# A change to a kernel

A Trainium2 kernel in raw Bass. Each change is traced through the code before it is run; then its result is given, and at the end why.

## The inputs

From the reference program:

~~~python
D_MODEL = 1024
BATCH = 1
SEQ = 256
DEPTH = 2
DEC_BATCH = 8
DEC_SEQ = 1
PAST_LEN = 1024
PAGE_SIZE = 128
N_A_LAYERS = DEPTH // 2
N_B_LAYERS = DEPTH - N_A_LAYERS
D_PLE = 256
D_FF = 2816
EPS = 1e-6
SSM_EXPAND = 2
D_INNER = SSM_EXPAND * D_MODEL
SSM_HEAD_DIM = 64
SSM_HEADS = D_INNER // SSM_HEAD_DIM
SSM_GROUPS = 8
HEADS_PER_GROUP = SSM_HEADS // SSM_GROUPS
D_STATE = 128
CONV_W = 4
CONV_DIM = D_INNER + 2 * SSM_GROUPS * D_STATE
SSD_CHUNK = 128
ATT_HEAD_DIM = 64
ATT_HEADS = D_MODEL // ATT_HEAD_DIM
ATT_KV_HEADS = 4
ATT_GROUP = ATT_HEADS // ATT_KV_HEADS
WINDOW = 128
Q_BLOCK = 128
ROPE_THETA = 10000.0
kernel_name = "yoco_mamba2_swa_sink_macaron_decoder_step"
F32 = jnp.float32
~~~

The reference program's inputs, by name, type and shape:

~~~text
x_prompt: float32 [1, 256, 1024]
x_sample: float32 [8, 1, 1024]
state_ssm: float32 [1, 8, 32, 64, 128]
state_conv: float32 [1, 8, 3, 4096]
cache_k: float32 [8, 128, 4, 64]
cache_v: float32 [8, 128, 4, 64]
p_prompt: float32 [2, 1, 256, 256]
p_sample: float32 [2, 8, 1, 256]
ffn1_norm: float32 [2, 1024]
ffn1_wi: float32 [2, 1024, 5632]
ffn1_wo: float32 [2, 2816, 1024]
mix_norm: float32 [2, 1024]
ffn2_norm: float32 [2, 1024]
ffn2_wi: float32 [2, 1024, 5632]
ffn2_wo: float32 [2, 2816, 1024]
ple_norm: float32 [2, 1024]
ple_gate: float32 [2, 1024, 1024]
ple_proj: float32 [2, 256, 1024]
ssm_in: float32 [1, 1024, 6176]
ssm_conv_w: float32 [1, 4, 4096]
ssm_conv_b: float32 [1, 4096]
ssm_dt_bias: float32 [1, 32]
ssm_a_log: float32 [1, 32]
ssm_d: float32 [1, 32]
ssm_norm: float32 [1, 2048]
ssm_out: float32 [1, 2048, 1024]
kv_norm: float32 [1024]
w_kv: float32 [1024, 512]
k_norm: float32 [64]
w_q: float32 [1, 1024, 1024]
q_norm: float32 [1, 64]
attn_sinks: float32 [1, 16]
w_o: float32 [1, 1024, 1024]
~~~

## The kernel

This version passes the check below. Parts that the changes do not touch are left out, as marked.

~~~python
from contextlib import ExitStack
import numpy as np
import concourse.bass as bass
from concourse import mybir
F32 = mybir.dt.float32
F32R = mybir.dt.float32r
ACT = mybir.ActivationFunctionType
ALU = mybir.AluOpType
AX = mybir.AxisListType
P = 128
D = 1024
KT = D // P
# ... lines 13 to 16 left out
EPS = 1e-6
# ... lines 18 to 31 left out
U0 = {}
for _name, _n in STAGES:
    U0[_name] = sum(n for _, n in STAGES[:len(U0)])
A0, _a = {}, 0
for _name, _n in STAGES:
    A0[_name] = _a
    if not (_name[:3] in ("f1o", "f2o") or _name in ("sout", "o")):
        _a += 4 * _n if _name[:2] == "pp" else _n
A0["end"] = _a
BSTAGE = {"f1o0": 0, "sout": 1, "f2o0": 2, "f1o1": 3, "o": 4, "f2o1": 5}
NORM = {"f1i0": 0, "sin": 1, "f2i0": 2, "pg0": 3, "f1i1": 4, "q": 5, "f2i1": 6, "pg1": 7}
POOLED = ["sin", "f2i0", "pg0", "f1i1", "q", "f2i1", "pg1"]
XREADY = {"f1i0": 0, "sin": 8, "f2i0": 16, "pg0": 24, "f1i1": 32, "q": 40, "f2i1": 48, "pg1": 56}
HREADY = {"f1o0": 0, "sout": FT, "f2o0": FT + XT, "f1o1": 2 * FT + XT, "o": 3 * FT + XT, "f2o1": 3 * FT + XT + 8}
C_ID, C_TRI, C_ONE, C_BLK, C_ROT, C_COS, C_SIN, C_MASK = 0, 128, 256, 384, 512, 640, 640 + N, 640 + 2 * N
C_IND, C_SEL = C_MASK + 384, C_MASK + 388
C_EPS = C_SEL + G
C_WIN = C_EPS + 1
C_EPQ = C_WIN + 38
C_SGN = C_EPQ + 1
NC_ = C_SGN + 1
G_F1, G_MIX, G_F2, G_PLE, G_KV = 0, 16, 32, 48, 64
V_CW, V_CB, V_D, V_NG, V_ALOG, V_DTB, V_KN, V_QN, V_SINKD, V_SINK = 72, 200, 232, 248, 264, 265, 266, 267, 268, 269
V_QS = 269 + AH
NV = V_QS + 1
DT_STEPS = 10
ATANH = (0.14006083166778943, 0.14000885871391391, 0.20010764547514603, 0.33333208128558084)
Z_FIRST = [0, 1, 2]
Z_AFTER = {0: [3, 4], 1: [5], 2: [6], 3: [7], 4: [8], 5: [9], 6: [10], 7: [11, 12, 13, 14, 15]}
SIN = [("dt", 0)] + [("z", _t) for _t in Z_FIRST]
for _g in range(G):
    SIN += [("conv", 4 * _g + _k) for _k in range(4)] + [("z", _t) for _t in Z_AFTER[_g]]
CONV_TILE = [t_ for _g in range(G) for t_ in (16 + _g, 24 + _g, 2 * _g, 2 * _g + 1)]
LAST_CONV = [SIN.index(("conv", 4 * _g + 3)) for _g in range(G)]
PRE_AT = 7
CHUNK_AT = [14, 17, 21, 25, 30, 35, 41, 46]
DEC_CONV_AT = [e_ + 1 for e_ in LAST_CONV]
DEC_SILU_AT = [e_ + 2 for e_ in LAST_CONV]
DEC_PROD_AT = [14] + [e_ + 3 for e_ in LAST_CONV[1:]]
DEC_AT = [16, 19, 23, 27, 32, 37, 43, 46]
GATE_AT = [19, 22, 26, 30, 36, 46, 48, 50]
NORM_AT = [t_ + 1 for t_ in GATE_AT]
SUMS_AT = [t_ + (g_ in (1, 3, 4)) for g_, t_ in enumerate(NORM_AT)]
ROOT_AT = [SUMS_AT[3], NORM_AT[7]]
APPLY_AT = 43
SLOTS = ROOT_AT[1] + 1
SPREAD_AT = [7, 8]
H0_BUF = [0, 1, 2, 0, 1, 2, 1, 1]
H0_FIRST = {9: 1, 13: 2}
H0_NEXT = {0: 3, 1: 4, 2: 5, 4: 6, 6: 7}
def sin_bank(j):
    return j if j < 4 else j + 1 if j < 7 else (j + 1) % 2
def h0_turn(g):
    return H0_BUF[:g + 1].count(H0_BUF[g])
def late_unit(n):
    if n < 17:
        return U0["f2i0"] + 10 + 2 * n
    if n < 40:
        return U0["pp0"] + n - 17
    return U0["f1i1"] + 4 + 5 * (n - 40) // 3
PAIRS = 8
Q_ROUNDS = [U0["q"] // RING, (U0["q"] + 6 + PAIRS) // RING + 1]
# ... lines 94 to 100 stand in the diff
    return base + j + 4 * i, (base + j) // RING + i, (base + j) % RING
def trunk_kernel(nc, weights, xT, g1, pT, cst, vec, convst, ssm0, kcT, vc_in, ck, cv,
                 y_out, ssm_p, conv_t, kv_p, ssm_s, conv_h, k_old, v_old, kv_new):
    dtx_rows = nc.dram_tensor("dtx_rows", (G, SEQS * 256), F32, kind="Internal").ap()
    stat_rows = nc.dram_tensor("stat_rows", (G, N), F32, kind="Internal").ap()
    with ExitStack() as ctx:
        def sb(name, shape, dt=F32):
            return ctx.enter_context(nc.sbuf_tensor(name, shape, dt))
        def sem(name):
            return ctx.enter_context(nc.semaphore(name))
        raw = sb("raw", [P, RING, UNIT])
        whi = sb("whi", [P, RING, UNIT], F32R)
        wlo = sb("wlo", [P, RING, UNIT], F32R)
        x = sb("x", [P, KT, N])
        xh = sb("xh", [P, KT, N], F32R)
        xl = sb("xl", [P, KT, N], F32R)
        sq = sb("sq", [P, KT * N])
        with nc.sbuf_tensor("under", [P, 2 * FT * N], F32) as under:
            h0buf = [under[:, o:o + 2048] for o in (0, 8 * N, 22 * N)]
            xraw = under[:, 16 * N:16 * N + 4 * 268].rearrange("p (k n) -> p k n", k=4)
            cbb = [under[:, 16 * N + 1072 + 256 * b:16 * N + 1328 + 256 * b] for b in range(2)]
            ones0, eps0, gain0 = under[:, 43 * N:43 * N + P], under[:, 43 * N + P:43 * N + P + 1], under[:, 43 * N + 132:43 * N + 132 + KT]
            isc = under[:, 40 * N:40 * N + 256]
            crow = under[:, 40 * N + 256:40 * N + 512]
            c_pad = [under[:, 40 * N + 512 + 258 * b:40 * N + 770 + 258 * b] for b in range(2)]
            late_b5 = under[:, 36 * N:36 * N + 2048]
            probs = [under[:, 8 * N + 768 * b:8 * N + 768 * b + 768].rearrange("p (b n) -> p b n", b=2) for b in range(2)]
            spread_q = under[:, 30 * N:35 * N]
            q_swap, sin_q = [under[:, (41 + b) * N:(42 + b) * N] for b in range(2)], under[:, 43 * N:44 * N]
            probs_t = [under[:, 8 * N + 1536 + 768 * b:8 * N + 2304 + 768 * b].rearrange("p (b n) -> p b n", b=2) for b in range(2)]
        hh = sb("hh", [P, FT, N], F32R)
        hl = sb("hl", [P, FT, N], F32R)
        xact = sb("xact", [P, CT, N])
        with nc.sbuf_tensor("xh2", [P, KT, N], F32R) as xh2, nc.sbuf_tensor("xl2", [P, KT, N], F32R) as xl2:
            pass
        zs = sb("zs", [P, XT, N])
        ph = sb("ph", [P, 2, N], F32R)
        pl = sb("pl", [P, 2, N], F32R)
        gu = sb("gu", [P, 4, N])
        rstd = sb("rstd", [P, N])
        cs = sb("cs", [P, NC_])
        vs = sb("vs", [P, NV])
        avec = sb("avec", [P, 1])
        gsq = sb("gsq", [P, 2, N])
        small = sb("small", [P, 1024])
        bank = [ctx.enter_context(nc.psum_tensor(f"bank{b}", [P, 512], F32)) for b in range(4)]
        scores_ = ctx.enter_context(nc.psum_tensor("bank45", [P, 2, 512], F32))
        bank += [scores_[:, 0, :], scores_[:, 1, :]]
        turned = ctx.enter_context(nc.psum_tensor("bank67", [P, 2, 512], F32))
        bank += [turned[:, 0, :], turned[:, 1, :]]
        ident, tri, ones = cs[:, C_ID:C_ID + P], cs[:, C_TRI:C_TRI + P], cs[:, C_ONE:C_ONE + P]
        eps = cs[:, C_EPS:C_EPS + 1]
        blk, rot = cs[:, C_BLK:C_BLK + P], cs[:, C_ROT:C_ROT + P]
        cosT, sinT, mask = cs[:, C_COS:C_COS + N], cs[:, C_SIN:C_SIN + N], cs[:, C_MASK:C_MASK + 384]
        sq3 = sq[:, :].rearrange("p (k n) -> p k n", k=KT)
        raw_landed = [sem(f"raw_landed{s}") for s in range(RING)]
        hi_ready = sem("hi_ready")
        lo_ready = sem("lo_ready")
        unit_used = sem("unit_used")
        a_free = sem("a_free")
        b_done = sem("b_done")
        b_free = sem("b_free")
        xh_ready = sem("xh_ready")
        xl_ready = sem("xl_ready")
        sq_ready = sem("sq_ready")
        sq_pair = sem("sq_pair")
        sums_done = sem("sums_done")
        std_ready = sem("std_ready")
        silu_done = sem("silu_done")
        h_ready = sem("h_ready")
        hh_ready = sem("hh_ready")
        hl_ready = sem("hl_ready")
        w_init = sem("w_init")
        gain_landed = sem("gain_landed")
        x_pair = [sem(f"x_pair{h}") for h in range(4)]
        half_landed = [sem(f"half_landed{s}") for s in range(2)]
# ... lines 177 to 183 stand in the diff
        ph_ready = sem("ph_ready")
        pl_ready = sem("pl_ready")
        pj_done = sem("pj_done")
        sig_done = sem("sig_done")
        dve_step = sem("dve_step")
        pool_step = sem("pool_step")
        stored = sem("stored")
        x_final = sem("x_final")
        conv_first = sem("conv_first")
        conv_sum = sem("conv_sum")
        conv_act = sem("conv_act")
        dt_d_step = sem("dt_d_step")
        dt_a_step = sem("dt_a_step")
        dec_sum = sem("dec_sum")
        dec_act = sem("dec_act")
        dec_pad = sem("dec_pad")
        pre_p = sem("pre_p")
        pre_d = sem("pre_d")
        pre_a = sem("pre_a")
        pre_const = sem("pre_const")
        hist_ready = sem("hist_ready")
        tail_copied = sem("tail_copied")
        dec_prod = sem("dec_prod")
        dec_copied = sem("dec_copied")
        dec_sel = sem("dec_sel")
        dec_read = sem("dec_read")
        dec_y = sem("dec_y")
        dtx_tr = sem("dtx_tr")
        dtx_row = sem("dtx_row")
        dtx_out = sem("dtx_out")
        h0_landed = [sem(f"h0_landed{b}") for b in range(3)]
        h0_used = sem("h0_used")
        ssd_in = sem("ssd_in")
        ssd_diff = sem("ssd_diff")
        ssd_sel = sem("ssd_sel")
        ssd_read = sem("ssd_read")
        ssd_exp = sem("ssd_exp")
        mask_set = sem("mask_set")
        ssd_mm = sem("ssd_mm")
        ssd_cb = sem("ssd_cb")
        ssd_part = sem("ssd_part")
        ssd_carry = sem("ssd_carry")
        ssd_isc = sem("ssd_isc")
        ssd_tr = sem("ssd_tr")
        ssd_y = sem("ssd_y")
        tok_ready = sem("tok_ready")
        z_silu = sem("z_silu")
        gated = sem("gated")
        gated_sq = sem("gated_sq")
        gated_pair = sem("gated_pair")
        gated_sum = sem("gated_sum")
        gated_std = sem("gated_std")
        stat_ready = sem("stat_ready")
        stat_out = sem("stat_out")
        stat_in = sem("stat_in")
        gn_ready = sem("gn_ready")
        st_out = [sem("st_out0"), sem("st_out1")]
        conv_out = sem("conv_out")
        late_a_in = [sem("late_a_in0"), sem("late_a_in1")]
        late_b_in = [sem("late_b_in0"), sem("late_b_in1")]
        late_scaled = sem("late_scaled")
        late_outer = sem("late_outer")
# ... lines 246 to 351 left out
        def link(eng, step, count, ins):
            count[0] += 1
            ins.then_inc(step, 1)
            eng.wait_ge(step, count[0])
        @block.sync
        def _(sp):
            sp.dma_start(gain0, g1).then_inc(gain_landed, 16)
            for h in range(4):
                sp.dma_start(x[:, 2 * h:2 * h + 2, :], xT[:, 2 * h:2 * h + 2, :]).then_inc(x_pair[h], 16)
# ... lines 361 to 371 left out
                    sp.dma_start(cs[:, :], cst).then_inc(init, 16)
                    sp.dma_start(convs, convst).then_inc(init, 16)
                    sp.dma_start(vs[:, :], vec).then_inc(w_init, 16)
            def load_rounds(first, last):
                with sp.Fori(first, last) as i:
                    for s in range(RING):
                        sp.wait_ge(lo_ready, i * RING + (s - RING + 1))
                        sp.dma_start(raw[:, s, :], weights[bass.ds(i * RING + s, 1)].rearrange("u p n -> p (u n)")).then_inc(raw_landed[s], 16)
            def swap_query(t):
                sp.wait_ge(a_free, A0["q"] + t + 1 + 4)
                if t >= 4:
                    sp.wait_ge(q_sin, t - 1)
                for b in range(4):
                    to, fr = 32 * b, 32 * (b ^ 1)
                    sp.dma_start(q_swap[t % 2][to:to + 32, :], qf[fr:fr + 32, t, :]).then_inc(q_swapped[t % 2], 16)
            load_rounds(2, Q_ROUNDS[0])
            for u in range(Q_ROUNDS[0] * RING, Q_ROUNDS[1] * RING):
                if u - 6 - U0["q"] in range(2, PAIRS):
                    swap_query(u - 6 - U0["q"])
                sp.wait_ge(lo_ready, u - RING + 1)
                sp.dma_start(raw[:, u % RING, :], weights[u]).then_inc(raw_landed[u % RING], 16)
            load_rounds(Q_ROUNDS[1], NU // RING)
            for u in range(NU // RING * RING, NU):
                sp.wait_ge(lo_ready, u - RING + 1)
                sp.dma_start(raw[:, u % RING, :], weights[u]).then_inc(raw_landed[u % RING], 16)
            for m in range(KT):
                sp.wait_ge(x_final, KT + m + 1)
                if m < KT - 1:
                    sp.dma_start(y_out[:, m, :], x[:, m, :]).then_inc(stored, 16)
                else:
                    sp.dma_start(y_out[:, m, 0:N // 2], x[:, m, 0:N // 2]).then_inc(stored, 16)
                    sp.wait_ge(x_final, KT + m + 2)
                    sp.dma_start(y_out[:, m, N // 2:N], x[:, m, N // 2:N]).then_inc(stored, 16)
            sp.wait_ge(stored, 16 * KT + 16)
        @block.tensor
        def _(pe):
            pe.sem_inc(unit_used, RING)
            def warm_up():
                pe.wait_ge(warm_ready, 1)
                for _ in range(WARM):
                    pe.matmul(bank[7][:, 0:N], hh[:, 0, 0:P], hh[:, 0, :], start=True, stop=True)
            def split_products(out, w, tile, rh, rl, start, stop):
                c = slice(tile * P, tile * P + P)
                pe.matmul(out, whi[:, w, c], rh, start=start, stop=False)
                pe.matmul(out, whi[:, w, c], rl, start=False, stop=False)
                return pe.matmul(out, wlo[:, w, c], rh, start=False, stop=stop)
            def unit_a(stage, i, j, b_wait=None, x_wait=False, rh=xh, rl=xl, kv_wait=False, banks=4):
                u, _, s = unit(U0[stage], i, j)
                out = bank[(A0[stage] + j) % banks]
                pe.wait_ge(lo_ready, u + 1)
                pe.wait_ge(a_free, A0[stage] + j + 4 * i + 5 - banks)
                if b_wait is not None:
                    pe.wait_ge(b_free, 8 * b_wait + (A0[stage] + j) % 4 + 1)
                for k in range(KT):
                    if x_wait:
                        pe.wait_ge(xl_ready, XREADY[stage] + k + 1)
                    if kv_wait:
                        pe.wait_ge(kvl_ready, k + 1)
                    mm = split_products(out[:, 0:N], s, k, rh[:, k, :], rl[:, k, :], k == 0, k == KT - 1)
                mm.then_inc(unit_used, 1)
            def sums(stage, b_wait=None):
                if stage == "sin":
# ... lines 434 to 439 stand in the diff
                    pe.wait_ge(b_free, 8 * b_wait + 5)
                if stage == "q":
                    for c in range(2):
                        mm = pe.matmul(bank[4][:, c:c + 1], sq3[:, 0, 128 * c:128 * c + 128], cs[:, C_EPQ:C_EPQ + 1], start=True, stop=True)
                    mm.then_inc(sums_done, 1)
                    return
                pe.matmul(bank[4][:, 0:N], ones0 if stage == "f1i0" else ones, sq3[:, 0, :], start=True, stop=True).then_inc(sums_done, 1)
            def unit_pair(stage, b_wait, sums_inside=True, rh=xh, rl=xl):
                u = U0[stage]
                banks_ = [(A0[stage] + j) % 4 for j in range(2)] if stage not in ("sin", "q") else [0, 1]
                for j in range(2):
                    pe.wait_ge(a_free, A0[stage] + j + 1)
                    if b_wait is not None:
                        pe.wait_ge(b_free, 8 * b_wait + banks_[j] + 1)
                pe.wait_ge(lo_ready, u + 2)
                if stage == "f1i1":
                    tile = lambda k: slice(k * P, k * P + P)
                    for k in range(KT):
                        pe.wait_ge(xh_ready, XREADY[stage] + k + 1)
                        for j in range(2):
                            for w in (whi, wlo):
                                pe.matmul(bank[banks_[j]][:, 0:N], w[:, (u + j) % RING, tile(k)], rh[:, k, :], start=k == 0 and w is whi, stop=False)
                    for k in range(KT):
                        pe.wait_ge(xl_ready, XREADY[stage] + k + 1)
                        for j in range(2):
                            mm = pe.matmul(bank[banks_[j]][:, 0:N], whi[:, (u + j) % RING, tile(k)], rl[:, k, :], start=False, stop=k == KT - 1)
                    mm.then_inc(unit_used, 2)
                    return
                for k in range(KT):
                    if sums_inside and k == KT - 1:
                        sums(stage, b_wait)
                    pe.wait_ge(xl_ready, XREADY[stage] + k + 1)
                    for j in range(2):
                        mm = split_products(bank[banks_[j]][:, 0:N], (u + j) % RING, k, rh[:, k, :], rl[:, k, :], k == 0, k == KT - 1)
                mm.then_inc(unit_used, 2)
            def first_units(stage, b_wait, rh=xh, rl=xl):
                if stage == "f1i0":
                    pe.wait_ge(a_free, A0[stage] + 2)
                    for h in range(KT // 2):
                        for j in range(2):
                            if h == 0:
                                pe.wait_ge(first_lo, j + 1)
                            if h == KT // 4:
                                pe.wait_ge(lo_ready, j + 1)
                            for k in (2 * h, 2 * h + 1):
                                pe.wait_ge(xl_ready, XREADY[stage] + k + 1)
                                mm = split_products(bank[j][:, 0:N], j, k, rh[:, k, :], rl[:, k, :], k == 0, k == KT - 1)
                    mm.then_inc(unit_used, 2)
                    unit_a(stage, 0, 2)
                    sums(stage)
                    unit_a(stage, 0, 3)
                    return
                unit_pair(stage, b_wait, stage != "f1i1", rh, rl)
                if stage == "f1i1":
                    sums(stage)
                for j in (2, 3):
                    unit_a(stage, 0, j, b_wait, rh=rh, rl=rl)
            def first_units_p(stage, b_wait):
                unit_pair(stage, b_wait)
                for j in range(2, KT):
                    unit_a(stage, 0, j)
            def query_unit(t, tiles=range(KT)):
# ... lines 502 to 525 left out
            def turn(t):
# ... lines 527 to 540 left out
                for c in range(2):
                    mm = pe.matmul(bank[2][:, 264 + 2 * c:266 + 2 * c], sq3[:, t, 128 * c:128 * c + 128], blk[:, 0:P:64], start=True, stop=True)
# ... lines 543 to 926 left out
        def _(act):
            steps = [0]
# ... lines 929 to 959 left out
            def square_x(m):
                act.activation(sq3[:, m, :], x[:, m, :], ACT.Square).then_inc(sq_ready, 1)
# ... lines 962 to 971 left out
            def root(stage):
                act.wait_ge(sums_done, NORM[stage] + 1)
                act.activation(rstd[:, :], bank[4][:, 0:N], ACT.Sqrt, scale=1.0 / D, bias=eps0 if stage == "f1i0" else eps).then_inc(std_ready, 1)
# ... lines 975 to 1052 left out
            for m in range(KT):
                if m % 2 == 0:
                    act.wait_ge(x_pair[m // 2], 16)
# ... lines 1056 to 1065 left out
            for m in range(POOL_SQUARES, KT):
# ... lines 1067 to 1261 left out
            def query_square(t):
# ... lines 1263 to 1266 left out
                act.activation(sq3[:, t, :], bank[QUERY_BANK[t]][:, 0:N], ACT.Square).then_inc(head_sq, 1)
# ... lines 1268 to 1349 left out
        def _(dve):
            steps = [0]
# ... lines 1352 to 1369 left out
            def add_b(stage, n, scale, gain, after):
                b = BSTAGE[stage]
                for m in range(KT):
# ... lines 1373 to 1376 left out
                    dve.scalar_tensor_tensor(out=x[:, m, :], in0=bank[m][:, 0:N], scalar=scale, in1=x[:, m, :],
                                             op0=ALU.mult, op1=ALU.add).then_inc(b_free, 1)
# ... lines 1379 to 1383 left out
            def row_factor(stage):
                dve.wait_ge(std_ready, NORM[stage] + (NORM[stage] < NORM["q"]))
                link(dve, dve_step, steps, dve.reciprocal(rstd[:, :], rstd[:, :]))
# ... lines 1387 to 1456 left out
            def gates(gate, layer, gain):
                def gated_add(j):
                    t_ = gu[:, j % 4, :]
                    dve.wait_ge(sig_done, KT * layer + j + 1)
                    link(dve, dve_step, steps, dve.tensor_tensor(t_, t_, pj[layer][j], ALU.mult))
                    dve.tensor_tensor(x[:, j, :], x[:, j, :], t_, ALU.add).then_inc(x_final, 1)
                row_factor(gate)
                if gain is None:
# ... lines 1465 to 1481 left out
                    for n_, h in enumerate(halves):
                        dve.wait_ge(last_gated, n_ + 1)
                        dve.tensor_tensor(x[:, KT - 1, h], x[:, KT - 1, h], t_[:, h], ALU.add).then_inc(x_final, 1)
# ... lines 1485 to 1492 left out
                if gain is not None:
                    for j in range(KT):
                        low_x(j, gain, XREADY["f1i1"], xh2, xl2)
                for j in (6, 7):
                    ahead(gate, 0, j)
            def low_kv(m):
                dve.wait_ge(kvh_ready, m + 1)
                dve.scalar_tensor_tensor(out=xl[:, m, :], in0=x[:, m, :], scalar=vs[:, G_KV + m:G_KV + m + 1],
                                         in1=xh[:, m, :].bitcast(F32), op0=ALU.mult, op1=ALU.subtract).then_inc(kvl_ready, 1)
            def low_p(layer):
                dve.wait_ge(ph_ready, layer + 1)
                dve.tensor_tensor(pl[:, :, :], gsq[:, :, :], ph[:, :, :].bitcast(F32), ALU.subtract).then_inc(pl_ready, 1)
            def key_norm():
                dve.wait_ge(k_std, 1)
                link(dve, dve_step, steps, dve.reciprocal(gu[:, 2:4, :], gu[:, 2:4, :]))
                for j in range(2):
                    dve.scalar_tensor_tensor(out=kf[:, j, :], in0=kf[:, j, :], scalar=vs[:, V_KN:V_KN + 1], in1=gu[:, 2 + j, :],
                                             op0=ALU.mult, op1=ALU.mult).then_inc(k_norm, 1)
            def key_rope():
                dve.wait_ge(k_rot, 1)
                dve.tensor_tensor(gu[:, 2, :], bank[6][:, 0:N], sinT, ALU.mult)
                link(dve, dve_step, steps, dve.tensor_tensor(gu[:, 3, :], bank[7][:, 0:N], sinT, ALU.mult))
                dve.wait_ge(k_cos, 2)
                for j in range(2):
                    dve.tensor_tensor(kf[:, j, :], gu[:, j, :], gu[:, 2 + j, :], ALU.add).then_inc(k_roped, 1)
            def head_mean(t):
                dve.wait_ge(rot_done, t + 1)
                if t >= 2:
                    dve.wait_ge(r_ready, t - 1)
                if t == PAIRS - 1:
                    dve.tensor_scalar(row_m, bank[2][:, 300:301], 64 * EPS * EPS, None, ALU.add)
                dve.tensor_tensor(m5[:, 0:4] if t == PAIRS - 1 else m4[t % 2], bank[2][:, 264:268], eps4, ALU.add).then_inc(m_ready, 1)
            def rope_sin(t):
                if t == 0:
                    dve.wait_ge(k_roped, 2)
                if t < 2:
                    dve.tensor_tensor(gu[:, 2 + t % 2, :], bank[2][:, 0:N], sinT, ALU.mult).then_inc(q_sin, 1)
                else:
                    dve.wait_ge(q_swapped[t % 2], 64 * (t // 2))
                    dve.tensor_tensor(gu[:, 2 + t % 2, :], q_swap[t % 2], sin_q, ALU.mult).then_inc(q_sin, 1)
            def rope_add(t):
                dve.wait_ge(q_cos, t + 1)
                dve.wait_ge(q_sin, t + 1)
                dve.tensor_tensor(qf[:, t, :], gu[:, t % 2, :], gu[:, 2 + t % 2, :], ALU.add).then_inc(roped, 1)
            dve.sem_inc(a_free, 4)
            dve.memset(hh[:, 0, :].bitcast(F32), 0.0).then_inc(warm_ready, 1)
            dve.wait_ge(gain_landed, 16)
            for m in range(KT):
                if m % 2 == 0:
                    dve.wait_ge(x_pair[m // 2], 16)
                dve.wait_ge(xh_ready, m + 1)
                dve.scalar_tensor_tensor(out=xl[:, m, :], in0=x[:, m, :], scalar=gain0[:, m:m + 1], in1=xh[:, m, :].bitcast(F32),
                                         op0=ALU.mult, op1=ALU.subtract).then_inc(xl_ready, 1)
                if m == 1:
                    for u in range(2):
                        dve.wait_ge(first_hi, u + 1)
                        dve.tensor_tensor(wlo[:, u, 0:HALF], raw[:, u, 0:HALF], whi[:, u, 0:HALF].bitcast(F32), ALU.subtract).then_inc(first_lo, 1)
                if m == 3:
                    for u in range(2):
                        dve.wait_ge(hi_ready, u + 1)
                        dve.tensor_tensor(wlo[:, u, HALF:UNIT], raw[:, u, HALF:UNIT], whi[:, u, HALF:UNIT].bitcast(F32), ALU.subtract).then_inc(lo_ready, 1)
            low_unit(*unit(0, 0, 2))
# ... lines 1555 to 1563 stand in the diff
            add_b("f1o0", FT, 0.5, G_MIX, "sin")
            dve.memset(xraw[:, :, 0:3], 0.0)
            t_, e_, m_, r_, q_, s2_, a_ = (xact[:, 8 + k, 0:66] for k in range(7))
            n_dt = [0]
            def dt_step(ins):
                link(dve, dt_d_step, n_dt, ins)
            def dt_take():
                dve.wait_ge(unit_used, U0["sin"] + 1 + RING)
                for q in range(4):
                    r, c = slice(32 * q, 32 * q + 32), slice(66 * q, 66 * q + 66)
                    ins = dve.tensor_tensor(t_[r], bank[0][r, c], rstd[r, c], ALU.mult)
                ins.then_inc(a_free, 1)
            def dt_series(ks):
                for k in ks:
                    dt_step(dve.scalar_tensor_tensor(out=a_, in0=a_, scalar=k, in1=s2_, op0=ALU.add, op1=ALU.mult))
            def dt_start():
                dve.wait_ge(dt_a_step, 5)
                dt_step(dve.reciprocal(r_, r_))
                dt_step(dve.tensor_tensor(q_, e_, r_, ALU.mult))
                dt_step(dve.tensor_tensor(s2_, q_, q_, ALU.mult))
                dt_step(dve.tensor_scalar(a_, s2_, ATANH[0], None, ALU.mult))
            def dt_end():
                dt_step(dve.scalar_tensor_tensor(out=a_, in0=a_, scalar=1.0, in1=q_, op0=ALU.add, op1=ALU.mult))
                dt_step(dve.scalar_tensor_tensor(out=a_, in0=a_, scalar=2.0, in1=m_, op0=ALU.mult, op1=ALU.add))
                dt_step(dve.tensor_scalar(t_, a_, avec[:, :], -1.0, ALU.mult, ALU.mult))
                assert n_dt[0] == DT_STEPS
            def conv_in(s_, c):
                if c >= 4:
                    dve.wait_ge(tail_copied, c - 3)
                take(xraw[:, c % 4, 3:3 + N], "sin", s_)
            def conv_taps(c):
                out, xr = xact[:, CONV_TILE[c], 0:T], xraw[:, c % 4, :]
                dve.wait_ge(conv_first, c + 1)
                for k in range(3):
                    if k > 0:
                        dve.wait_ge(conv_sum, 3 * c + k)
                    dve.scalar_tensor_tensor(out=out, in0=xr[:, k:k + T], scalar=vs[:, V_CW + CT * k + c:V_CW + CT * k + c + 1], in1=out,
                                             op0=ALU.mult, op1=ALU.add).then_inc(conv_sum, 1)
            def z_take(s_, t):
                if t == 8:
                    dve.wait_ge(hist_ready, 1)
                    dve.wait_ge(conv_out, 16)
                take(zs[:, t, :], "sin", s_)
            def pre_tokens():
                dve.wait_ge(pre_p, 1)
                for c in range(2):
                    dve.tensor_copy(dtT[c], bank[4][:, 64 * c + 32:64 * c + 64])
                    ins = dve.tensor_copy(da4[c].rearrange("p (k h) -> p k h", k=4), bank[4][:, 64 * c:64 * c + 32].unsqueeze(1).to_broadcast([P, 4, HEADS]))
                ins.then_inc(pre_d, 1)
                for k in (0, 32):
                    ins = dve.tensor_tensor(dgl[k:k + 32], ident[k:k + 32, k:k + 32].unsqueeze(1).to_broadcast([32, SEQS, HEADS]),
                                            dd[k:k + 32, T:N].unsqueeze(2).to_broadcast([32, SEQS, HEADS]), ALU.mult)
                ins.then_inc(pre_d, 1)
            def pre_sums():
                dve.wait_ge(pre_p, 2)
                cum_ps = bank[5][:, 0:128].rearrange("p (c k h) -> p c k h", c=2, k=2)
                dve.tensor_copy(tok[:, :, 0, :], cum_ps[:, :, 0, :])
                link(dve, dve_step, steps, dve.tensor_copy(tok[:, :, 2, :], cum_ps[:, :, 1, :]))
                dve.tensor_tensor(tok[:, :, 1, :], tok[:, :, 2, :], tok[:, :, 0, :], ALU.subtract).then_inc(pre_d, 1)
                dve.wait_ge(pre_a, 1)
                for k in (32, 96):
                    ins = dve.tensor_tensor(cum4[k:k + 32], bank[2][k:k + 32, 0:256], cum4[k:k + 32].bitcast(F32), ALU.subtract)
                link(dve, dve_step, steps, ins)
# ... lines 1627 to 1659 left out
            def carry(k):
# ... lines 1661 to 1668 left out
                link(dve, dve_step, steps, dve.tensor_tensor(by_head(h1), by_head(h1), heads(tok[:, 1, 2, 4 * g:4 * g + 4]), ALU.mult))
                if g >= 2:
                    dve.wait_ge(st_out[g % 2], 16 * (g // 2))
                dve.tensor_tensor(state[:, g % 2, :], h1, bank[3][:, 0:256], ALU.add).then_inc(ssd_carry, 1)
# ... lines 1673 to 1675 left out
            def finish(g):
                dve.wait_ge(ssd_tr, g + 1)
                for n_ in range(2):
                    xt_ = xact[:, 2 * g + n_, 0:T]
                    ins = dve.scalar_tensor_tensor(out=xt_, in0=xt_, scalar=vs[:, V_D + 2 * g + n_:V_D + 2 * g + n_ + 1],
                                                   in1=bank[6][:, 256 * n_:256 * n_ + 256], op0=ALU.mult, op1=ALU.add)
# ... lines 1682 to 1784 left out
            def decode_products():
                dve.wait_ge(roped, PAIRS)
                dve.wait_ge(dec_key, 1)
                for b in range(2):
                    ins = dve.tensor_tensor(by_half(prod, b), qf[:, :, T:N].rearrange("p (k i) s -> p k s i", k=2),
                                            own_k[b].unsqueeze(3).to_broadcast([P, 2, SEQS, 4]), ALU.mult)
                ins.then_inc(dec_d, 1)
            def decode_maxima():
                dve.wait_ge(dec_p, 1)
                dve.wait_ge(r_ready, PAIRS)
                link(dve, dve_step, steps, dve.tensor_scalar(dS, bank[0][:, 0:129], row_r, None, ALU.mult))
                link(dve, dve_step, steps, dve.tensor_reduce(dm[:, 0:1], dS, AX.X, ALU.max))
                link(dve, dve_step, steps, dve.tensor_scalar(dm[:, 0:1], dm[:, 0:1], vs[:, V_SINKD:V_SINKD + 1], None, ALU.max))
# ... lines 1798 to 1801 left out
            def decode_outputs():
                dve.wait_ge(dec_p, 3)
                for b in range(2):
                    hs = slice(64 * b, 64 * b + 64)
                    by_row = lambda a: a.rearrange("p (k s i) -> p k s i", k=2, s=SEQS)
                    link(dve, dve_step, steps, dve.tensor_tensor(by_row(od[hs, :]), by_half(bank[0][hs, 384:512], b),
                                                                 vf[hs, :, T:N].unsqueeze(3).to_broadcast([64, 2, SEQS, 4]), ALU.mult))
                    ins = dve.tensor_tensor(o32[hs].rearrange("p (k i) s -> p k s i", k=2), by_row(od[hs, :]), by_row(bank[0][hs, 0:64]), ALU.add)
                ins.then_inc(dec_d, 1)
            def decode_prob():
                dve.wait_ge(dec_a, 1)
                link(dve, dve_step, steps, dve.tensor_tensor(dm[:, 4:5], dm[:, 2:3], dm[:, 3:4], ALU.add))
                link(dve, dve_step, steps, dve.reciprocal(dm[:, 4:5], dm[:, 4:5]))
                link(dve, dve_step, steps, dve.tensor_scalar(dP, dP, dm[:, 4:5], None, ALU.mult))
                dve.tensor_scalar(dgP, ident, dP[:, 128:129], None, ALU.mult).then_inc(dec_d, 1)
            def maxima(t):
# ... lines 1818 to 1820 left out
                link(dve, dve_step, steps, dve.tensor_reduce(mx[p][:, 2:4], scores_[:, :, 128:384], AX.X, ALU.max))
                dve.wait_ge(r_ready, t + 1)
                link(dve, dve_step, steps, dve.scalar_tensor_tensor(out=mx[p], in0=mx[p], scalar=-1.0, in1=r4[:, 4 * t:4 * t + 4], op0=ALU.mult, op1=ALU.mult))
# ... lines 1824 to 1826 left out
            def probabilities(t):
                p = t % 2
                dve.wait_ge(s_exp, t + 1)
                link(dve, dve_step, steps, dve.tensor_tensor(rr[p], rs[p], es[p], ALU.add))
                link(dve, dve_step, steps, dve.reciprocal(rr[p], rr[p]))
# ... lines 1832 to 1837 left out
                              vs[:, V_SINK:V_SINK + AH].rearrange("p (t b) -> p t b", t=PAIRS).unsqueeze(2).to_broadcast([P, PAIRS, 2, 2]), -1.0, None, ALU.mult)
            dve.wait_ge(sums_done, NORM["q"] + 1)
            link(dve, dve_step, steps, dve.tensor_scalar(eps4.rearrange("p (c b) -> p c b", c=2), bank[4][:, 0:2].unsqueeze(2).to_broadcast([P, 2, 2]),
                                                         64 * EPS * EPS, None, ALU.add))
            key_rope()
            head_mean(0)
            rope_sin(0)
            rope_add(0)
            for s_ in range(3, PAIRS):
                maxima(s_ - 3)
                if s_ == 3:
                    head_mean(1)
                rope_sin(s_ - 2)
                rope_add(s_ - 2)
                if s_ >= 5:
                    low_o(s_ - 5)
                ahead("q", 0, s_ - 3)
                probabilities(s_ - 3)
                head_mean(s_ - 1)
            maxima(5)
            rope_sin(6)
            rope_add(6)
            low_o(3)
            head_mean(7)
            ahead("q", 0, 5)
            probabilities(5)
            rope_sin(7)
            rope_add(7)
            maxima(6)
            decode_products()
            low_o(4)
            probabilities(6)
            decode_maxima()
            low_o(5)
            maxima(7)
            decode_prob()
            decode_turned()
            probabilities(7)
            low_o(6)
            ahead("q", 0, 6)
            decode_outputs()
            dve.wait_ge(dec_o, 1)
            dve.tensor_tensor(hl[:, 0:KT, T:N], o32, hh[:, 0:KT, T:N].bitcast(F32), ALU.subtract).then_inc(dec_l, 1)
            ahead("q", 0, 7)
            low_o(7)
            ahead("pp1", 0, 0)
            ahead("pp1", 0, 1)
            ahead_all("o", 8)
            add_b("o", 8, 1.0, G_F2 + 8, "f2i1")
            ffn_in("f2i1", "f2o1", 3)
            ahead_all("f2o1", FT)
            add_b("f2o1", FT, 0.5, G_PLE + 8, "pg1")
            gates("pg1", 1, None)
        @block.gpsimd
        def _(pool):
            steps = [0]
            def add_squares(stage):
                n = 7 * POOLED.index(stage)
                first = squares(stage)
                for m in range(1, KT):
                    pool.wait_ge(sq_ready, first + m + 1)
                    if m > 1:
# ... lines 1900 to 1913 stand in the diff
            pool.dma_start(v_old, cv).then_inc(old_out, 16)
            pool.wait_ge(init, 32)
            pool.wait_ge(w_init, 16)
            pool.dma_start(conv_h, convs[:, :, 1:3, :]).then_inc(conv_out, 16)
            add_squares("sin")
            pool.wait_ge(sums_done, 2)
            pool.dma_start(h0buf[0], ssm0[0]).then_inc(h0_landed[0], 16)
            taps = lambda k, g0, g1: vs[:, V_CW + CT * k + 4 * g0:V_CW + CT * k + 4 * g1].unsqueeze(2).to_broadcast([P, 4 * (g1 - g0), SEQS])
            link(pool, pool_step, steps, pool.tensor_tensor(hist, convs[:, :, 0, :], taps(0, 0, G), ALU.mult))
            link(pool, pool_step, steps, pool.tensor_tensor(hist, hist, vs[:, V_CB:V_CB + CT].unsqueeze(2).to_broadcast([P, CT, SEQS]), ALU.add))
            for k in (1, 2):
                link(pool, pool_step, steps, pool.tensor_tensor(hwork, convs[:, :, k, :], taps(k, 0, G), ALU.mult))
                ins = pool.tensor_tensor(hist, hist, hwork, ALU.add)
                if k == 1:
                    link(pool, pool_step, steps, ins)
            ins.then_inc(hist_ready, 1)
            pool.wait_ge(hist_ready, 1)
            pool.tensor_copy(ident_r, ident)
            link(pool, pool_step, steps, pool.tensor_scalar(mask_r, tri, -1.0, 1e30, ALU.add, ALU.mult))
            for c in range(2):
                link(pool, pool_step, steps, pool.tensor_copy(diffR[c][64:128].rearrange("p (k l) -> p k l", k=4),
                                                              cs[64:128, C_IND:C_IND + 4].unsqueeze(2).to_broadcast([64, 4, P])))
                ins = pool.tensor_copy(diffL[c][0:64], ones[0:64])
                link(pool, pool_step, steps, ins) if c == 0 else ins.then_inc(pre_const, 1)
            pool.wait_ge(pre_const, 1)
            def tail_copy(s_, c):
                pool.wait_ge(a_free, A0["sin"] + s_ + 1 + 4)
                pool.tensor_copy(tailraw[:, c, :], xraw[:, c % 4, T:T + 3 + SEQS]).then_inc(tail_copied, 1)
            def dec_conv(g):
                pool.wait_ge(tail_copied, 4 * g + 4)
                if g >= 2:
                    pool.wait_ge(dec_act, g - 1)
                link(pool, pool_step, steps, pool.tensor_tensor(dsum[g % 2], tailraw[:, 4 * g:4 * g + 4, 3:3 + SEQS], taps(3, g, g + 1), ALU.mult))
                pool.tensor_tensor(dsum[g % 2], dsum[g % 2], hist[:, 4 * g:4 * g + 4, :], ALU.add).then_inc(dec_sum, 1)
            def dec_products(g):
                pool.wait_ge(dec_act, g + 1)
                if g == 0:
                    pool.wait_ge(pre_a, 3)
                tiles = slice(2 * g, 2 * g + 2)
                pool.tensor_tensor(t1d[:, tiles, :], dact[:, g, 2:4, :], vs[:, V_D + 2 * g:V_D + 2 * g + 2].unsqueeze(2).to_broadcast([P, 2, SEQS]), ALU.mult)
                pool.tensor_tensor(dtx_d[:, g].rearrange("p s t -> p t s"), dact[:, g, 2:4, :], dt_d[:, tiles, :], ALU.mult)
                pool.tensor_tensor(bc_d[:, g, :], dact[:, g, 0, :], dact[:, g, 1, :], ALU.mult).then_inc(dec_prod, 1)
            def dec_outputs(g):
                tiles = slice(2 * g, 2 * g + 2)
                pool.wait_ge(dec_read, g + 1)
                link(pool, pool_step, steps, pool.tensor_tensor(t1d[:, tiles, :], t1d[:, tiles, :], w1[g % 2], ALU.add))
                pool.tensor_tensor(xact[:, tiles, T:N], t1d[:, tiles, :], w2[g % 2], ALU.add).then_inc(dec_y, 1)
            def pair_squares(g):
                pool.wait_ge(gated_sq, g + 1)
                pool.tensor_tensor(gsq[:, 0, :], gsq[:, 0, :], gsq[:, 1, :], ALU.add).then_inc(gated_pair, 1)
            def stats_out(b):
                pool.wait_ge(stat_ready, b + 1)
                pool.dma_start(stat_rows[4 * b:4 * b + 4, :], st[0:P:32, :]).then_inc(stat_out, 16)
            def stats_in(b):
                pool.wait_ge(stat_out, 16 * (b + 1))
                pool.dma_start(xact[:, 8 * b:8 * b + 8:2, :], stat_rows[4 * b:4 * b + 4, :].unsqueeze(0).to_broadcast([P, 4, N])).then_inc(stat_in, 16)
            for s_ in range(SLOTS):
                if s_ in NORM_AT[:G - 1]:
                    pair_squares(NORM_AT.index(s_))
                if s_ == 9:
                    pool.memset(c_pad[0], 0.0)
# ... lines 1975 to 2016 left out
            def late_piece(n):
# ... lines 2018 to 2026 left out
                else:
                    pool.wait_ge(late_scaled, 4 * q + k - 3)
                    pool.wait_ge(late_outer, 8 * q + 2 * (k - 3))
                    pool.tensor_tensor(part, part, late_b(q)[:, cols], ALU.add).then_inc(late_sum, 1)
# ... lines 2031 to 2047 left out
            link(pool, pool_step, steps, pool.memset(minus_half, -0.5))
# ... lines 2049 to 2057 left out
            link(pool, pool_step, steps, pool.memset(spread_q[:, 0:1024], 0.0))
            add_squares("q")
            pool.wait_ge(sq_pair, 7 * POOLED.index("q") + 7)
            pool.tensor_copy(mean_dec.rearrange("p (r s i) -> p r s i", s=SEQS, i=4), sq3[:, 0, T:N].unsqueeze(1).unsqueeze(3).to_broadcast([P, 4, SEQS, 4])).then_inc(dec_mean, 1)
# ... lines 2062 to 2068 left out
            def inverse_root(r, m, u, n, done):
                link(pool, pool_step, steps, pool.tensor_tensor(r, m, minus_half[:, 0:n], ALU.pow))
                link(pool, pool_step, steps, pool.tensor_tensor(u, r, r, ALU.mult))
                link(pool, pool_step, steps, pool.tensor_tensor(u, u, m, ALU.mult))
                link(pool, pool_step, steps, pool.tensor_scalar(u, u, -0.5, 1.5, ALU.mult, ALU.add))
# ... lines 2074 to 2089 left out
            for t in range(PAIRS - 1):
                pool.wait_ge(m_ready, t + 1)
                inverse_root(r4[:, 4 * t:4 * t + 4], m4[t % 2], u5[:, 0:4], 4, r_ready)
                if t == 5:
                    pool.wait_ge(head_sq, PAIRS)
                    for b in range(2):
                        ins = pool.tensor_scalar(sq_dec.rearrange("p (k b s i) -> p b k i s", k=2, b=2, s=SEQS)[:, b],
                                                 sq3[:, :, T:N].rearrange("p (k i) s -> p k i s", k=2), blk[:, 64 * b:64 * b + 1], None, ALU.mult)
# ... lines 2098 to 2127 left out
def constants():
# ... lines 2129 to 2146 left out
    c[:, C_EPS] = EPS
    c[:, C_EPQ] = 64 * EPS / D
# ... lines 2149 to 2151 left out
def kernel(**inputs):
# ... lines 2153 to 2193 left out
    ins = {k: nc.dram_tensor(k, v_.shape, mybir.dt.from_np(v_.dtype), kind="ExternalInput").ap() for k, v_ in arrays.items()}
# ... lines 2195 to 2214 left out
~~~

## The check

Each version is built for the chip and then run in the instruction-level simulator with its race detector on. The run must end, and the outputs must be finite and agree with the reference within bounds. A version can fail by a data race, a semaphore race, a deadlock, NaN or inf, wrong values, a read of memory that it has not written, or a refusal by the build. The simulator fills memory that was never written with NaN and refuses most reads of bytes that still belong to an earlier tile.

## Change 1, to the kernel above

~~~diff
--- before.py
+++ after.py
@@ -94,7 +94,7 @@
 QUERY_BANK = [0, 1, 3, 1, 0, 1, 0, 1]
 EMBED_BANK = [0, 1, 2, 1, 2, 1, 6, 5]
 FIRST_EMBED_BANK = [4, 5, 6, 7] + [(A0["pp0"] + _m) % 4 for _m in range(4)]
-POOL_SQUARES = 3
+POOL_SQUARES = 0
 def squares(stage):
     return 8 * NORM[stage] - POOL_SQUARES
 def unit(base, i, j):
@@ -177,7 +177,7 @@
         first_hi = sem("first_hi")
         first_lo = sem("first_lo")
         warm_ready = sem("warm_ready")
-        first_part = sem("first_part")
+        ones_set = sem("ones_set")
         first_sum = sem("first_sum")
         init = sem("init")
         p_landed = sem("p_landed")
@@ -434,6 +434,7 @@
                     pe.wait_ge(init, 32)
                 if stage == "f1i0":
                     pe.wait_ge(first_sum, 1)
+                    pe.wait_ge(ones_set, 1)
                 else:
                     pe.wait_ge(sq_pair, 7 * POOLED.index(stage) + 7)
                 if b_wait is not None:
@@ -1555,9 +1556,10 @@
             rest = sq3[:, POOL_SQUARES, :]
             for m in range(POOL_SQUARES + 1, KT):
                 dve.wait_ge(sq_ready, m - POOL_SQUARES + 1)
-                link(dve, dve_step, steps, dve.tensor_tensor(rest, rest, sq3[:, m, :], ALU.add))
-            dve.wait_ge(first_part, 1)
-            dve.tensor_tensor(sq3[:, 0, :], sq3[:, 0, :], rest, ALU.add).then_inc(first_sum, 1)
+                if m == KT - 1:
+                    dve.tensor_tensor(rest, rest, sq3[:, m, :], ALU.add).then_inc(first_sum, 1)
+                else:
+                    link(dve, dve_step, steps, dve.tensor_tensor(rest, rest, sq3[:, m, :], ALU.add))
             low_unit(*unit(0, 0, 3))
             ffn_in("f1i0", "f1o0", 0)
             ahead_all("f1o0", FT)
@@ -1900,14 +1902,7 @@
                         pool.wait_ge(sq_pair, n + m - 1)
                     pool.tensor_tensor(sq3[:, 0, :], sq3[:, 0, :], sq3[:, m, :], ALU.add).then_inc(sq_pair, 1)
             pool.memset(ones0, 1.0)
-            pool.memset(eps0, EPS)
-            for m in range(POOL_SQUARES):
-                if m % 2 == 0:
-                    pool.wait_ge(x_pair[m // 2], 16)
-                link(pool, pool_step, steps, pool.tensor_tensor(sq3[:, m, :], x[:, m, :], x[:, m, :], ALU.mult))
-                if m > 0:
-                    ins = pool.tensor_tensor(sq3[:, 0, :], sq3[:, 0, :], sq3[:, m, :], ALU.add)
-                    link(pool, pool_step, steps, ins) if m < POOL_SQUARES - 1 else ins.then_inc(first_part, 1)
+            pool.memset(eps0, EPS).then_inc(ones_set, 1)
             pool.wait_ge(unit_used, 6 + RING)
             pool.dma_start(k_old, ck).then_inc(old_out, 16)
             pool.wait_ge(unit_used, 14 + RING)
~~~

### Trace

1. The hunks in order.
- H1: `POOL_SQUARES` goes from 3 to 0. This alters `squares(stage)`, the ACT loop `range(POOL_SQUARES, KT)`, and the DVE `rest` slice and loop.
- H2: the semaphore `first_part` is replaced by `ones_set`.
- H3: PE `sums("f1i0")` gains `pe.wait_ge(ones_set, 1)`.
- H4: the DVE reduction now runs in `sq3[:, 0, :]`, and its last add increments `first_sum`. The wait on `first_part` and the merging add go.
- H5: Pool loses its squares, its `x_pair` waits and `first_part`. The `eps0` memset increments `ones_set`.

2. H1, the count of `sq_ready`. `square_x(m)` increments once per tile. Formerly f1i0 gave m = 3..7, five increments, and `squares("sin")` was 8*1-3 = 5. Now it is m = 0..7, eight increments, and `squares("sin")` is 8. In `add_squares("sin")` the wait for m = 1 is `first + m + 1` = 10, meaning eight f1i0 squares plus sin squares 0 and 1. For m = 7 it is 16. For "f2i0", NORM 2, the base is 16 and m = 1 waits for 18. At "q", NORM 5, the base is 40. Each base equals the total of the earlier stages at eight apiece, so no wait is early or unreachable. The loop body at line 1067 is left out; the shown header and `square_x` are what the count rests on.

3. Does ACT have x[:, 0..2] before it squares them? Its earlier loop over m in `range(KT)` waits `x_pair[m // 2]` to 16 for every even m, so all four pairs have landed before the square loop begins. Nothing rested on Pool's removed waits for ACT. Square is already the function in use, and its operands are SBUF fp32 for both input and output, so the three new calls are legal.

4. H4 by hand. `rest = sq3[:, 0, :]`, loop m = 1..7.
- m = 1: wait `sq_ready` >= 2. The increments all come from ACT, whose queue the Trainium skill gives as strict FIFO, and each is attached to its activation. So sq3[0] and sq3[1] are both written. The sum goes into sq3[0], and `link` makes DVE wait on `dve_step`.
- m = 4: wait 5; sq3[4] is written; the previous add is complete by its link.
- m = 7: wait 8, reached exactly by the last ACT square. The branch `m == KT - 1` adds and increments `first_sum`.

The skill warns that a DVE read-after-write is not safe without a semaphore. Each add is linked before the next, and the last add has no DVE reader: next comes `low_unit(*unit(0, 0, 3))`, which works on weights. `link` raises its counter only when called, so one unlinked add leaves `dve_step` and `steps` matching.

5. Is the total complete? Squares 0 through 7 each enter once: sq3[0] as the seed and sq3[1..7] as addends. Formerly Pool summed 0..2, DVE summed 3..7 and a last add merged them. The set is the same and the fp32 order differs, which is rounding.

6. H5 and H3, who writes `ones0` before PE reads it. The removed chain was Pool `first_part` -> DVE -> `first_sum` -> PE, and it had also carried the `ones0` and `eps0` memsets. With Pool out of the sum, `first_sum` says nothing about them. PE now waits `ones_set` >= 1 before the matmul with `ones0`. The increment sits on the second memset, so does it cover the first? The skill says each Q7 core starts instruction N+1 only after finishing its own share of N, and that completion needs all eight cores. Completion of `eps0` therefore implies every core has finished its share of `ones0`. The warning about cores not being a barrier concerns the next Pool instruction reading another core's partitions, and neither memset reads anything.

7. `eps0` is read by ACT in `root("f1i0")` as bias, after `sums_done` >= 1. That increment comes from the PE matmul issued after `ones_set`, which is attached to the `eps0` memset itself. The order Pool -> PE -> ACT is closed, so no NaN from an unwritten bias. In addresses, `ones0` is 43N..43N+127, `eps0` is 43N+128 and `gain0` starts at 43N+132, so the memsets do not meet the gain load.

8. Are the bytes of `ones0` later reused too early? They belong to `under`, over which `hh`/`hl` lie. The consumer of the f1i0 norm passes through `std_ready` (`row_factor` waits on it), which follows `sums_done`, which follows `ones_set`. A writer after that is ordered behind both memsets and both readers. The body of `ffn_in` is left out, so which line writes there is not visible.

9. Reuse of `sq3`. ACT's sin square writes sq3[0] again. ACT first passes `root("f1i0")` on `sums_done`, which follows PE's read of sq3[0] and, by `first_sum`, every DVE read of sq3[1..7]. Pool's `add_squares("sin")` is behind `sq_ready` >= 10, so it also comes after. Pool no longer touches `sq3` or `x` in f1i0, removing accesses rather than adding any. DVE's later overwrite of x[0..2] in `add_b` follows `std_ready` or its descendants, and ACT issues root after its squares in its FIFO.

10. Deadlock? DVE: `low_unit` for unit 2, then waits on ACT squares, then `low_unit` for unit 3. PE: the pair, unit 2, `sums`, unit 3. `sums` needs `first_sum` and `ones_set`; neither needs unit 3. Pool reaches `ones_set` with no prior wait in the printed lines, and its next wait, `unit_used` 6 + RING, comes afterwards. ACT's square loop keeps its place with three more instructions. No cycle appears.

11. Semaphores: `ones_set` and `first_sum` each have a single printed increment and the wait value 1. `pool_step` loses both counts and increments together. Every printed use of `first_part` is removed; omitted regions cannot be checked.

12. Weighing: no fault found. The riskiest new access is PE's read of `ones0`, now detached from the data chain; `pe.wait_ge(ones_set, 1)` closes it, and `sums_done` passes the order to `eps0`. The forecast is a pass, with residual doubt only for the unseen ACT lines.

Verdict before the run: it passes the check (chance of passing: 92 in 100).

### Result

The version passed the check.

## Why change 1 passed

A near version failed with a data race:

~~~text
RaceCondition: Single-core race (core 0)
READ(under) without proper synchronization with prior op WRITE(under) which is Pool instruction #5, but this READ is only synchronized with Pool instructions through #4.
Prior Instruction I-10462 :  PL Memset out=[dt.float32@under_set+11352:[[11616, 128], [1, 128]]] mode=Const constant=1065353216 
Current Instruction I-381 :  PE Matmult wait:S[first_sum]>=1 out=[dt.float32@bank45_set:[[1024, 128], [1, 264]]] in=[dt.float32@sq_set:[[2112, 128], [1, 264]], dt.float32@under_set+11352:[[11616, 128], [1, 128]]] start_tensor_calc=True stop_tensor_calc=True tile_size=(128, 128) tile_position=(0, 0)  update:S[sums_done]++1
~~~

From that version to this one:

~~~diff
--- before.py
+++ after.py
@@ -178,4 +178,5 @@
         first_lo = sem("first_lo")
         warm_ready = sem("warm_ready")
+        ones_set = sem("ones_set")
         first_sum = sem("first_sum")
         init = sem("init")
@@ -434,4 +435,5 @@
                 if stage == "f1i0":
                     pe.wait_ge(first_sum, 1)
+                    pe.wait_ge(ones_set, 1)
                 else:
                     pe.wait_ge(sq_pair, 7 * POOLED.index(stage) + 7)
@@ -1901,5 +1903,5 @@
                     pool.tensor_tensor(sq3[:, 0, :], sq3[:, 0, :], sq3[:, m, :], ALU.add).then_inc(sq_pair, 1)
             pool.memset(ones0, 1.0)
-            pool.memset(eps0, EPS)
+            pool.memset(eps0, EPS).then_inc(ones_set, 1)
             pool.wait_ge(unit_used, 6 + RING)
             pool.dma_start(k_old, ck).then_inc(old_out, 16)
~~~

The weak place is `ones0`, the weight operand of PE's f1i0 sum. In the original kernel Pool's `first_part`, raised after both memsets, was awaited by DVE before it raised `first_sum`, so PE's wait on `first_sum` also covered the memsets. The change takes Pool out of the sum: `first_sum` now comes from DVE adding eight ACT squares, and says nothing about Pool.

The near version has this change without `ones_set`. Its message names PE Matmult I-381, waiting only `S[first_sum]>=1`, against Pool memset I-10462 at `under_set+11352`, which is 43*264, the start of `ones0`; PE was synchronized with Pool only through #4, and the memset is #5. The lines that differ are the `ones_set` declaration, `pool.memset(eps0, EPS).then_inc(ones_set, 1)` and `pe.wait_ge(ones_set, 1)`.

The increment sits on the later memset. By the skill, a core starts the next Pool instruction after finishing its own share, and completion needs all eight cores. Both memsets start at partition 0 and span the same partitions, so it covers both. ACT's read of `eps0` follows through `sums_done`; without `ones_set` it would likely race too (not run). The deciding rule, that a read needs a semaphore chain from its writer on another engine, comes from the message and the skill's account of unsynchronized engines.

On a chip. No chip run of this version is shown, and a pass in the simulator leaves that open.

The trace in hindsight. The forecast was right. Step 6 decided it: it found that the removed chain had also carried the memsets, and that `ones_set` replaces it; step 7 carried the order on to `eps0`. The recounts hold: bases 8, 16 and 40, waits 2, 5 and 8, and `eps0` at 43N+128 before `gain0` at 43N+132.

Steps 2 and 9 leaned on left-out ACT lines and step 8 on the left-out `ffn_in`; steps 2 and 8 said so. The pass settles in the simulator their doubts about the `sq_ready` totals, the reuse of `sq3` and the reuse of the `ones0` bytes.

To carry over. When a change takes an engine out of a reduction, list every earlier write on that engine that the removed semaphore also ordered, here constant memsets, and check that each reader on another engine is still ordered behind them, by a new wait or through a chain from one, as ACT is here through `sums_done`.
